# A change to a kernel

A Trainium2 kernel in Tile for eight cores. Each change is traced through the code before it is run; then its result is given, and at the end why.

## The inputs

From the reference program:

~~~python
D_MODEL = 1024
BATCH = 1
SEQ = 1024
DEPTH = 1
D_MIX = D_MODEL
SB_HEADS = 8
HEAD_DIM = 64
SB_WIDTH = SB_HEADS * HEAD_DIM
CONV_GROUPS = 8
CONV_WIDTH = D_MIX - SB_WIDTH
CONV_K = 3
SB_BLOCK = 128
N_KEYS = 128
N_EXPERTS = N_KEYS * N_KEYS
PEER_HEADS = 8
PEER_DK = 256
D_HALF = PEER_DK // 2
PEER_TOPK = 16
PEER_CHUNK = 128
EPS = 1e-6
kernel_name = "hymba_sb_conv_peer_block"
_drawn_inputs = setup_float32
def setup_float32(seed: int = 0) -> dict:
    key = jax.random.key(0)
    ks = jax.random.split(key, 14)
    f32 = jnp.float32
    nrm = lambda k, shape, s: jax.random.normal(k, shape, f32) * s
    gain = lambda k, shape: 1.0 + 0.02 * jax.random.normal(k, shape, f32)
    return {
        "x": jax.random.normal(ks[0], (BATCH, SEQ, D_MODEL), f32),
        "mix_norm_g": gain(ks[1], (DEPTH, D_MODEL)),
        "w_in": nrm(ks[2], (DEPTH, D_MODEL, 3 * SB_WIDTH + 3 * CONV_WIDTH), D_MODEL ** -0.5),
        "conv_w": nrm(ks[3], (DEPTH, CONV_K, CONV_WIDTH), 0.5),
        "conv_b": nrm(ks[4], (DEPTH, CONV_WIDTH), 0.02),
        "attn_out_g": gain(ks[5], (DEPTH, SB_WIDTH)),
        "conv_out_g": gain(ks[6], (DEPTH, CONV_WIDTH)),
        "w_out": nrm(ks[7], (DEPTH, D_MIX, D_MODEL), D_MIX ** -0.5),
        "ffn_norm_g": gain(ks[8], (DEPTH, D_MODEL)),
        "peer_wq": nrm(ks[9], (DEPTH, D_MODEL, PEER_HEADS * PEER_DK), D_MODEL ** -0.5),
        "peer_keys": nrm(ks[10], (DEPTH, 2, PEER_HEADS, N_KEYS, D_HALF), D_HALF ** -0.5),
        "peer_u": nrm(ks[11], (DEPTH, N_EXPERTS, D_MODEL), D_MODEL ** -0.5),
        "peer_v": nrm(ks[12], (DEPTH, N_EXPERTS, D_MODEL), 0.5),
        "final_norm_g": gain(ks[13], (D_MODEL,)),
    }
def setup_float32(seed=0):
    import zlib
    import numpy as np
    out = dict(_drawn_inputs(seed))
    spreads = {}
    factors = {}
    for name, (base, spread) in spreads.items():
        noise = np.random.default_rng([zlib.crc32(name.encode()), seed]).standard_normal(out[name].shape)
        drawn = base * np.exp(spread * noise) if base else spread * noise
        out[name] = __import__('jax').numpy.asarray(drawn.astype(out[name].dtype))
    for name, factor in factors.items():
        out[name] = (out[name] * factor).astype(out[name].dtype)
    return out
def setup_inputs():
    return {k: jnp.asarray(v).astype(jnp.bfloat16) for k, v in setup_float32(0).items()}
~~~

## The kernel

This version passes the check below.

~~~python
import concourse.bass as bass
from concourse import mybir
from concourse.kernels.custom_comms.mesh import tile_mesh_reducescatter_device
ACT = mybir.ActivationFunctionType
OP = mybir.AluOpType
BF = mybir.dt.bfloat16
F32 = mybir.dt.float32
I32 = mybir.dt.int32
AX = mybir.AxisListType
GROUPS = [list(range(8))]
def input_shard_spec():
    return {
        "peer_u": (None, ("core_a", "core_b", "hbm"), None),
        "peer_v": (None, ("core_a", "core_b", "hbm"), None),
    }
def kernel(tc, ins, outs):
    nc = tc.nc
    x_d = ins["x"][0]
    w_in_d = ins["w_in"][0]
    w_out_d = ins["w_out"][0]
    wq_d = ins["peer_wq"][0]
    keys_d = ins["peer_keys"][0]
    u_d = ins["peer_u"][0]
    v_d = ins["peer_v"][0]
    out_d = outs[0][0]
    pid = nc.sync.partition_id()
    def exchange(out_ap, in_ap, stream=None, **pat):
        with tc.collective(replica_groups=GROUPS, shared_outs=[out_ap], sems=1, stream=stream) as cc:
            (recv,) = cc.sems
            inc = cc.remote_dma_broadcast_einops(out_ap, in_ap, remote_sem=recv, **pat)
            cc.wait_inc(recv, inc, acquire=[out_ap])
    pers_cm = tc.sbuf_pool(name="pers", bufs=1)
    pers = pers_cm.__enter__()
    ps_cm = tc.psum_pool(name="psum", bufs=1)
    ps = ps_cm.__enter__()
    def mm_tile(shape=(128, 512), dt=F32):
        return ps.tile(list(shape), dt, name="mm", tag="mm", bufs=3)
    def ut_tile(shape=(128, 8, 128), dt=BF):
        return ps.tile(list(shape), dt, name="ut", tag="ut", bufs=2)
    def av_tile(shape=(128, 512), dt=F32):
        return ps.tile(list(shape), dt, name="av", tag="av", bufs=1)
    def w_tile(shape=(128, 512), dt=F32):
        return ps.tile(list(shape), dt, name="wps", tag="wps", bufs=2)
    def after(inst, target):
        tc.add_manual_dep(inst.ins, target.ins.name, mybir.DependencyInfo(mybir.DependencyClass.Sync, mybir.DependencyReason.DATA), reason="order")
    ut_cm = tc.sbuf_pool(name="utp", bufs=1, side="right")
    utp = ut_cm.__enter__()
    wsrc = pers.tile([128, 512], BF, name="wsrc")
    nc.vector.memset(wsrc[:], 0.0)
    negones = pers.tile([128, 128], BF, name="negones")
    nc.vector.memset(negones[:], -1.0)
    df = pers.tile([128, 128], F32, name="df")
    di = ii = pers.tile([128, 128], I32, name="ii")
    nc.gpsimd.iota(di[:], [[1, 128]], base=0, channel_multiplier=-1)
    nc.vector.tensor_copy(df[:], di[:])
    ident = pers.tile([128, 128], BF, name="ident")
    nc.vector.tensor_single_scalar(ident[:], df[:], 0.0, op=OP.is_equal)
    mhalf = pers.tile([128, 1], F32, name="mhalf")
    nc.vector.memset(mhalf[:], -0.5)
    nc.gpsimd.iota(ii[:], [[1, 128]], base=0, channel_multiplier=0)
    cmask = pers.tile([128, 128], BF, name="cmask")
    negL = pers.tile([128, 128], BF, name="negL")
    half2 = pers.tile([128, 2], BF, name="half2")
    pair = pers.tile([128, 128], F32, name="pair")
    identf = pers.tile([128, 128], F32, name="identf")
    iot = pers.tile([128, 128, 16], BF, name="iot")
    def consts_attention():
        nc.vector.tensor_single_scalar(cmask[:], df[:], 0.0, op=OP.is_gt)
        nc.vector.tensor_scalar(negL[:], df[:], 0.0, -1.0, op0=OP.is_le, op1=OP.mult)
        nc.vector.memset(half2[:], 0.0)
        nc.vector.memset(half2[0:64, 0:1], 1.0)
        nc.vector.memset(half2[64:128, 1:2], 1.0)
    def consts_late(tmp):
        iob = tmp.tile([128, 128], BF, name="iob")
        nc.vector.tensor_copy(iob[:], ii[:])
        nc.vector.tensor_copy(iot[:], iob[:].unsqueeze(2).to_broadcast([128, 128, 16]))
        nc.vector.memset(eps[:], 1e-6)
        pai = tmp.tile([128, 64], I32, name="pai")
        nc.gpsimd.iota(pai[:], [[0, 64]], base=0, channel_multiplier=1)
        nc.vector.tensor_scalar(pai[:], pai[:], 15, 2, op0=OP.bitwise_and, op1=OP.logical_shift_left)
        paf = tmp.tile([128, 64], F32, name="paf")
        iaf = tmp.tile([128, 64], F32, name="iaf")
        nc.vector.tensor_copy(paf[:], pai[:])
        nc.vector.tensor_copy(iaf[:], ii[:, 0:64])
        nc.vector.tensor_tensor(out=paf[:], in0=iaf[:], in1=paf[:], op=OP.subtract)
        for dq in range(4):
            nc.vector.tensor_single_scalar(sel[:, dq, :], paf[:], float(dq), op=OP.is_equal)
        pmi = tmp.tile([64, 64], I32, name="pmi")
        nc.gpsimd.iota(pmi[:], [[0, 64]], base=0, channel_multiplier=1)
        nc.vector.tensor_single_scalar(pmi[:], pmi[:], 2, op=OP.logical_shift_right)
        pmf = tmp.tile([64, 64], F32, name="pmf")
        nc.vector.tensor_copy(pmf[:], pmi[:])
        iof = tmp.tile([64, 64], F32, name="iof")
        nc.vector.tensor_single_scalar(pmi[:], ii[0:64, 0:64], 2, op=OP.logical_shift_right)
        nc.vector.tensor_copy(iof[:], pmi[:])
        nc.vector.tensor_tensor(out=pair4[:], in0=iof[:], in1=pmf[:], op=OP.is_equal)
    def spread_gain(tmp):
        s4i = tmp.tile([4, 64], I32, name="s4i")
        nc.vector.tensor_single_scalar(s4i[:], ii[0:4, 0:64], 3, op=OP.bitwise_and)
        s4f = tmp.tile([4, 64], F32, name="s4f")
        nc.vector.tensor_copy(s4f[:], s4i[:])
        sel4 = tmp.tile([4, 64], BF, name="sel4")
        nc.vector.tensor_scalar(sel4[:], s4f[:], df[0:4, 0:1], 0.0, op0=OP.add, op1=OP.is_equal)
        fgp = w_tile([64, 256])
        nc.tensor.matmul(fgp[:], lhsT=sel4[:], rhs=fraw[:], start=True, stop=True)
        nc.vector.tensor_copy(fg[:], fgp[:])
    UT = utp.tile([128, 16, 8, 128], BF, name="UT")
    xn_all = [utp.tile([128, 8, 8, 64], BF, name=f"xn_all{h}") for h in range(2)]
    xnT = [pers.tile([128, 8, 64], BF, name=f"xnT{h}") for h in range(2)]
    x1 = [pers.tile([128, 512], F32, name=f"x1_{h}") for h in range(2)]
    keysT = pers.tile([128, 16, 128], BF, name="keysT")
    fg = pers.tile([64, 256], BF, name="fg")
    sel = pers.tile([128, 4, 64], BF, name="sel")
    pair4 = pers.tile([64, 64], F32, name="pair4")
    eps = pers.tile([64, 1], F32, name="eps")
    dr_cm = tc.tile_pool(name="dram", bufs=1, space=bass.MemoryType.DRAM)
    dr = dr_cm.__enter__()
    x1d = [dr.tile([64, 1024], F32, name=f"x1d{h}") for h in range(2)]
    gT = pers.tile([128, 24], F32, name="gT")
    cT = pers.tile([128, 4], F32, name="cT")
    def rstd(ms, scale, rows):
        t = pers.tile([128, ms.shape[1]], F32, name="rs_t", tag="rs_t", bufs=4)
        r = pers.tile([128, ms.shape[1]], F32, name="rs_r", tag="rs_r", bufs=4)
        nc.vector.tensor_scalar(t[:rows], ms, scale, 1e-6, op0=OP.mult, op1=OP.add)
        nc.gpsimd.tensor_tensor(out=r[:rows], in0=t[:rows], in1=mhalf[:rows].to_broadcast([rows, ms.shape[1]]), op=OP.pow)
        return r
    mid_cm = tc.sbuf_pool(name="mid", bufs=1)
    mid = mid_cm.__enter__()
    wq = [mid.tile([128, 4, 2048], BF, name=f"wq{k}", offset=16384 * k) for k in range(2)]
    wout = mid.tile([128, 8, 1024], BF, name="wout", offset=32768)
    us_cm = tc.sbuf_pool(name="ustp", bufs=1, side="right", reuse_waits="tile")
    us = us_cm.__enter__()
    fc_cm = tc.sbuf_pool(name="frontC", bufs=1)
    fc = fc_cm.__enter__()
    fa_cm = tc.sbuf_pool(name="frontA", bufs=1)
    fa = fa_cm.__enter__()
    graw = fc.tile([24, 128], BF, name="graw")
    nc.scalar.dma_start(out=graw[0:8, :], in_=ins["mix_norm_g"][0].rearrange("(r f) -> r f", r=8))
    nc.scalar.dma_start(out=graw[8:16, :], in_=ins["ffn_norm_g"][0].rearrange("(r f) -> r f", r=8))
    nc.scalar.dma_start(out=graw[16:24, 0:64], in_=ins["attn_out_g"][0].rearrange("(r f) -> r f", r=8))
    nc.scalar.dma_start(out=graw[16:24, 64:128], in_=ins["conv_out_g"][0].rearrange("(r f) -> r f", r=8))
    fraw = fc.tile([4, 256], BF, name="fraw")
    nc.scalar.dma_start(out=fraw[:], in_=ins["final_norm_g"].rearrange("(q c) -> q c", q=4))
    craw = fc.tile([4, 128], BF, name="craw")
    nc.gpsimd.memset(craw[:], 0.0)
    xt = []
    def load_x(n):
        t = mid.tile([128, 1024], BF, name=f"xt{n}", offset=2048 * n)
        nc.sync.dma_start(out=t[:], in_=x_d[n * 128:(n + 1) * 128, :])
        xt.append(t)
    wS = fa.tile([128, 8, 3, 2, 64], BF, name="wS")
    w_in_v = w_in_d.rearrange("(c p) (s f) -> p c s f", p=128, s=6)
    def load_w(s):
        nc.sync.dma_start(out=wS[:, :, s % 3, s // 3, :], in_=w_in_v[:, :, s, bass.ds(pid * 64, 64)])
    load_x(0)
    load_x(1)
    load_w(0)
    load_w(3)
    load_x(2)
    load_x(3)
    for s in (1, 4, 2, 5):
        load_w(s)
    nc.sync.dma_start(out=craw[0:3, 64:128], in_=ins["conv_w"][0][:, bass.ds(pid * 64, 64)])
    nc.sync.dma_start(out=craw[3:4, 64:128], in_=ins["conv_b"][:, bass.ds(pid * 64, 64)])
    for n in range(4, 8):
        load_x(n)
    selr = fa.tile([8, 4, 128], BF, name="selr")
    u_v = u_d.rearrange("(j e) d -> j e d", e=128)
    ust = []
    def load_u(j):
        t = us.tile([128, 1024], BF, name="ust", tag="ust", bufs=12)
        d = nc.sync.dma_start(out=t[:], in_=u_v[j])
        if j >= 6:
            after(d, sqi[0])
        ust.append(t)
    x_own = []
    for h in range(2):
        t = fc.tile([128, 512], BF, name=f"xown{h}")
        for dh in range(2):
            nc.sync.dma_start(out=t[64 * dh:64 * dh + 64, :], in_=x_d[bass.ds(pid * 64 + 512 * h, 64), dh * 512:(dh + 1) * 512])
        x_own.append(t)
    for r0 in (0, 4):
        for part in range(2):
            nc.sync.dma_start(out=wout[64 * part:64 * part + 64, r0:r0 + 4], in_=w_out_d[512 * part + 64 * r0:512 * part + 64 * r0 + 256, :].rearrange("(r p) d -> p r d", p=64))
    for j in range(6):
        load_u(j)
    kraw = us.tile([128, 16, 128], BF, name="kraw")
    wq_v = wq_d.rearrange("(c p) n -> p c n", p=128)
    def load_wq(c, target):
        after(nc.sync.dma_start(out=wq[c // 4][:, c % 4, :], in_=wq_v[:, c, :]), target)
    def load_rest():
        for j in range(6, 16):
            load_u(j)
        for two in range(2):
            nc.sync.dma_start(out=kraw[:, two::2, :], in_=keys_d[two].rearrange("h n d -> n h d"))
    def ut_group(j, eng="v"):
        tp = ut_tile()
        for c in range(8):
            nc.tensor.transpose(tp[:, c, :], ust[j][:, c * 128:(c + 1) * 128], ident[:])
        if eng == "a":
            nc.scalar.copy(UT[:, j], tp[:])
        else:
            nc.vector.tensor_copy(UT[:, j], tp[:])
    def keys_group(q):
        tp = ut_tile()
        for k in range(8):
            nc.tensor.transpose(tp[:, k, :], kraw[:, q * 8 + k, :], ident[:])
        nc.vector.tensor_copy(keysT[:, q * 8:(q + 1) * 8, :], tp[:])
    ms_cm = tc.manual_schedule(engines={mybir.EngineType.PE, mybir.EngineType.DVE, mybir.EngineType.Activation})
    ms_cm.__enter__()
    def warm(n):
        wt = av_tile()
        for k in range(n):
            nc.tensor.matmul(wt[:], lhsT=negones[:], rhs=wsrc[:], start=True, stop=True)
    def gains():
        gps = ut_tile([128, 24])
        nc.tensor.transpose(gps[:], graw[:], ident[0:24, 0:24])
        nc.vector.tensor_copy(gT[:], gps[:])
    def conv_gains():
        gps = ut_tile([128, 4])
        nc.tensor.transpose(gps[:], craw[:], ident[0:4, 0:4])
        nc.vector.tensor_copy(cT[:], gps[:])
    g_mix, g_ffn, g_out = gT[:, 0:8], gT[:, 8:16], gT[:, 16:24]
    def scale_w(g):
        for c in range(8):
            w = wS[:, c, g]
            if c >= 5:
                nc.scalar.activation(w, w, ACT.Copy, scale=g_mix[:, c:c + 1])
            else:
                nc.vector.tensor_scalar(w, w, g_mix[:, c:c + 1], None, op0=OP.mult)
    xT = mid.tile([128, 8, 1024], BF, name="xT", offset=16384)
    pj = [fc.tile([128, 1024], BF, name=f"pj{g}") for g in range(3)]
    ssq = [fa.tile([128, 4], F32, name=f"ss{th}") for th in range(2)]
    rb = [fa.tile([128, 512], F32, name=f"rb{th}") for th in range(2)]
    def xtr(n, eng="v"):
        tp = ut_tile()
        for c in range(8):
            nc.tensor.transpose(tp[:, c, :], xt[n][:, c * 128:(c + 1) * 128], ident[:])
        (nc.scalar.copy if eng == "a" else nc.vector.tensor_copy)(xT[:, :, n * 128:(n + 1) * 128], tp[:])
    def sqx(n, eng="a"):
        acc = ssq[n // 4][:, n % 4:n % 4 + 1]
        if eng == "a":
            junk = fa.tile([128, 1024], BF, name="junk", tag="junk", bufs=1)
            nc.scalar.activation(junk[:], xt[n][:], ACT.Square, accum_out=acc)
        else:
            junkv = fa.tile([128, 1024], BF, name="junkv", tag="junkv", bufs=1)
            nc.vector.tensor_tensor_reduce(out=junkv[:], in0=xt[n][:], in1=xt[n][:], scale=1.0, scalar=0.0, op0=OP.mult, op1=OP.add, accum_out=acc)
    rrow = {}
    def rows_a(th):
        rrow[th] = rstd(ssq[th][:], 1.0 / 1024, 128)
    def rows_b(th):
        r = rrow[th]
        rhl = fa.tile([128, 8], BF, name="rhl", tag="rhl", bufs=2)
        nc.vector.tensor_copy(rhl[:, 0:4], r[:])
        nc.vector.tensor_tensor(out=rhl[:, 4:8], in0=r[:], in1=rhl[:, 0:4], op=OP.subtract)
        rTp = ut_tile([8, 128])
        nc.tensor.transpose(rTp[:], rhl[:], ident[:])
        rTs = fa.tile([8, 128], BF, name="rTs", tag="rTs", bufs=2)
        nc.vector.tensor_copy(rTs[:], rTp[:])
        rrow[th] = rTs
    def rows_c(th):
        rbp = w_tile()
        for k in range(4):
            nc.tensor.matmul(rbp[:, k * 128:(k + 1) * 128], lhsT=selr[:, k, :], rhs=rrow[th][:], start=True, stop=True)
        nc.scalar.copy(rb[th][:], rbp[:])
    pps = {}
    def proj_mm(th, g, hooks={}):
        sl = slice(th * 512, (th + 1) * 512)
        p = pps[th, g] = mm_tile()
        for c in range(8):
            if c in hooks:
                hooks[c](th)
            nc.tensor.matmul(p[:], lhsT=wS[:, c, g].rearrange("p a b -> p (a b)"), rhs=xT[:, c, sl], start=(c == 0), stop=(c == 7))
    def proj_ev(th, g, part=None):
        sl = slice(th * 512, (th + 1) * 512)
        p = pps[th, g]
        if part == "q":
            nc.vector.scalar_tensor_tensor(qz[0:64, sl], p[0:64], 0.125, rb[th][0:64], op0=OP.mult, op1=OP.mult)
        elif part == "g":
            nc.vector.tensor_tensor(out=pj[0][64:128, sl], in0=p[64:128], in1=rb[th][64:128], op=OP.mult)
        else:
            nc.vector.tensor_tensor(out=pj[g][:, sl], in0=p[:], in1=rb[th][:], op=OP.mult)
    qz = fc.tile([128, 1024], BF, name="qz")
    nc.gpsimd.memset(qz[64:128, :], 0.0)
    vt = fc.tile([128, 8, 2, 64], BF, name="vt")
    def vtr(th):
        vps = ut_tile([128, 4, 64])
        for k in range(4):
            n = 4 * th + k
            nc.tensor.transpose(vps[:, k, :], pj[2][0:64, n * 128:(n + 1) * 128], ident[0:64, 0:64])
        nc.scalar.copy(vt[:, 4 * th:4 * th + 4], vps[:].unsqueeze(2).to_broadcast([128, 4, 2, 64]))
    consts_attention()
    nc.vector.tensor_single_scalar(identf[:], df[:], 0.0, op=OP.is_equal)
    nc.vector.tensor_copy(pair[:], identf[:])
    for po in (0, 64):
        nc.vector.tensor_copy(pair[po:po + 64, 64 - po:128 - po], identf[po:po + 64, po:po + 64])
    seltmp = fa.tile([8, 4], F32, name="seltmp")
    nc.vector.tensor_tensor(out=seltmp[:], in0=identf[0:8, 0:4], in1=identf[0:8, 4:8], op=OP.add)
    nc.vector.tensor_copy(selr[:], seltmp[:].unsqueeze(2).to_broadcast([8, 4, 128]))
    warm(8)
    xtr(0)
    sqx(0)
    xtr(1)
    sqx(1)
    gains()
    scale_w(0)
    warm(1)
    xtr(2)
    sqx(2)
    xtr(3)
    sqx(3)
    warm(1)
    rows_a(0)
    scale_w(1)
    fb_cm = tc.sbuf_pool(name="frontB", bufs=1)
    fb = fb_cm.__enter__()
    send = fb.tile([128, 1024], BF, name="send")
    hi = slice(64, 128)
    u = fb.tile([128, 1026], BF, name="u")
    nc.vector.memset(u[hi, 0:2], 0.0)
    dg = fb.tile([128, 3, 128], BF, name="dg")
    def conv_taps():
        conv_gains()
        for k in range(3):
            nc.vector.tensor_scalar(dg[hi, k, :], ident[hi, :], cT[hi, k:k + 1], None, op0=OP.mult)
    def conv_u(h):
        a, b = 512 * h, 512 * h + 512
        nc.vector.tensor_tensor(out=u[hi, a + 2:b + 2], in0=pj[1][hi, a:b], in1=pj[2][hi, a:b], op=OP.mult)
    def conv_y(h):
        a, b = 512 * h, 512 * h + 512
        yp = w_tile()
        for k in range(3):
            nc.tensor.matmul(yp[:], lhsT=dg[hi, k, :], rhs=u[hi, a + k:b + k], start=(k == 0), stop=(k == 2))
        nc.vector.scalar_tensor_tensor(send[hi, a:b], yp[hi], cT[hi, 3:4], pj[0][hi, a:b], op0=OP.add, op1=OP.mult)
    kT = pj[1]
    sp, S = {}, {}
    def z1(h, *js):
        for j in js:
            z_one(h, j)
    def z_one(h, j):
        nj = 4 * h + 4
        c0 = max(0, 128 * j - 512 * h)
        zp = mm_tile()
        nc.tensor.matmul(zp[:, c0:512], lhsT=kT[:, j * 128:(j + 1) * 128], rhs=qz[:, 512 * h + c0:512 * h + 512], start=True, stop=True)
        s_ = fb.tile([128, 512], BF, name="sp", tag="sp", bufs=8)
        nc.scalar.activation(s_[:, c0:512], zp[:, c0:512], ACT.Softplus)
        diag = j >= 4 * h
        if diag:
            nc.vector.tensor_tensor(out=s_[:, c0:c0 + 128], in0=s_[:, c0:c0 + 128], in1=cmask[:], op=OP.mult)
        sp[h, j] = (s_, c0, diag)
        if j == nj - 1:
            S[h, j - 1] = s_
        elif j > 0:
            prev = S[h, j]
            nxt = fb.tile([128, 512], BF, name="S", tag="S", bufs=6)
            e0 = c0
            if diag:
                e0 = c0 + 128
                nc.vector.tensor_copy(nxt[:, c0:e0], s_[:, c0:e0])
            if e0 < 512:
                nc.vector.tensor_tensor(out=nxt[:, e0:512], in0=prev[:, e0:512], in1=s_[:, e0:512], op=OP.add)
            S[h, j - 1] = nxt
    ats = {}
    def logits(h, j):
        s_, c0, diag = sp[h, j]
        lp = mm_tile()
        nc.tensor.matmul(lp[:, c0:512], lhsT=kT[:, j * 128:(j + 1) * 128], rhs=qz[:, 512 * h + c0:512 * h + 512], start=True, stop=False)
        if j < 4 * h + 3:
            c1 = sp[h, j + 1][1]
            nc.tensor.matmul(lp[:, c1:512], lhsT=negones[:], rhs=S[h, j][:, c1:512], start=False, stop=False)
        nc.tensor.matmul(lp[:, c0:512], lhsT=negL[:], rhs=s_[:, c0:512], start=False, stop=True)
        at = fb.tile([128, 512], BF, name="at", tag="at", bufs=4)
        nc.scalar.activation(at[:, c0:512], lp[:, c0:512], ACT.Exp)
        if diag:
            nc.vector.tensor_tensor(out=at[:, c0:c0 + 128], in0=at[:, c0:c0 + 128], in1=cmask[:], op=OP.min)
        ats[h, j] = at
    avp = {}
    def av(h, j):
        s_, c0, diag = sp[h, j]
        if j == 4 * h + 3:
            avp[h] = av_tile()
            nc.tensor.matmul(avp[h][:], lhsT=negones[:], rhs=wsrc[:], start=True, stop=False)
        nc.tensor.matmul(avp[h][:, c0:512], lhsT=vt[:, j].rearrange("p a b -> p (a b)"), rhs=ats[h, j][:, c0:512], start=False, stop=(j == 0))
    rvs = []
    def exch_o(h):
        nc.vector.tensor_copy(send[0:64, h * 512:(h + 1) * 512], avp[h][0:64])
        rv = fb.tile([128, 8, 64], BF, name="rv", tag="rv", bufs=1)
        exchange(rv[:], send[:, h * 512:(h + 1) * 512], rearrange="R p (S t) -> S p R t")
        rvs.append(rv)
    sqi = []
    ogs = {}
    def ogain(h):
        rv = rvs[h]
        rg = fb.tile([128, 8, 64], BF, name="rg", tag="rg", bufs=1)
        nc.vector.tensor_tensor(out=rg[:], in0=rv[:], in1=g_out.unsqueeze(2).to_broadcast([128, 8, 64]), op=OP.mult)
        sq = fb.tile([128, 8, 64], BF, name="sq", tag="sq", bufs=1)
        sqi.append(nc.vector.tensor_tensor(out=sq[:], in0=rv[:], in1=rv[:], op=OP.mult))
        ogs[h] = rg, sq
    def oproj(h):
        rg, sq = ogs[h]
        sps = ut_tile([128, 2], F32)
        wps = [w_tile() for _ in range(2)]
        for r in range(8):
            for part in range(2):
                rows_ = slice(64 * part, 64 * part + 64)
                for dh in range(2):
                    nc.tensor.matmul(wps[part][64 * dh:64 * dh + 64, :], lhsT=rg[rows_, r, :], rhs=wout[rows_, r, dh * 512:(dh + 1) * 512], start=(r == 0), stop=(r == 7))
            if r == 1:
                for dh in range(2):
                    for r2_ in range(8):
                        nc.tensor.matmul(sps[64 * dh:64 * dh + 64], lhsT=sq[:, r2_, :], rhs=half2[:], start=(r2_ == 0), stop=(r2_ == 7))
        rr = rstd(sps[:], 1.0 / 512, 128)
        acc = x1[h]
        nc.vector.scalar_tensor_tensor(acc[:], wps[0][:], rr[:, 0:1], x_own[h][:], op0=OP.mult, op1=OP.add)
        nc.vector.scalar_tensor_tensor(acc[:], wps[1][:], rr[:, 1:2], acc[:], op0=OP.mult, op1=OP.add)
        for dh in range(2):
            nc.sync.dma_start(out=x1d[h][:, dh * 512:(dh + 1) * 512], in_=acc[64 * dh:64 * dh + 64, :])
    xnf = [fb.tile([128, 512], F32, name="xnf", tag="xnf", bufs=1) for h in range(2)]
    ss2s = {}
    def fnorm_a(h):
        acc = x1[h]
        junk2 = fb.tile([128, 512], BF, name="junk2", tag="junk2", bufs=1)
        ss2 = fb.tile([128, 1], F32, name="ss2", tag="ss2", bufs=2)
        nc.scalar.activation(junk2[:], acc[:], ACT.Square, accum_out=ss2[:])
        ss2s[h] = ss2
    def fnorm(h):
        acc = x1[h]
        ss2 = ss2s[h]
        sp2 = ut_tile([128, 1], F32)
        nc.tensor.matmul(sp2[:], lhsT=pair[:], rhs=ss2[:], start=True, stop=True)
        r2 = rstd(sp2[:], 1.0 / 1024, 128)
        nc.vector.tensor_scalar(xnf[h][:], acc[:], r2[:, 0:1], None, op0=OP.mult)
    def xntr(h):
        tp = ut_tile([128, 4, 128], F32)
        for k in range(4):
            nc.tensor.transpose(tp[:, k, :], xnf[h][:, k * 128:(k + 1) * 128], identf[:])
        i = nc.vector.tensor_tensor(out=xnT[h][:].rearrange("p (dh k) t -> p k dh t", dh=2), in0=tp[:].rearrange("p k (dh t) -> p k dh t", dh=2), in1=g_ffn.rearrange("p (dh k) -> p k dh", dh=2).unsqueeze(3).to_broadcast([128, 4, 2, 64]), op=OP.mult)
        exchange(xn_all[h][:], xnT[h][:], repeat="R p c i -> S p R c i")
        return i
    proj_mm(0, 0)
    def rows_b0(th):
        rows_b(th)
        scale_w(2)
        sqx(4)
    proj_mm(0, 1, {4: rows_b0, 6: rows_c})
    proj_ev(0, 0, "q")
    proj_ev(0, 1)
    xtr(4)
    xtr(5)
    proj_ev(0, 0, "g")
    z1(0, 3, 2, 1, 0)
    logits(0, 3)
    logits(0, 2)
    proj_mm(0, 2)
    spread_gain(fa)
    sqx(5)
    sqx(6)
    conv_taps()
    proj_ev(0, 2)
    conv_u(0)
    logits(0, 1)
    logits(0, 0)
    vtr(0)
    xtr(6)
    xtr(7, "a")
    sqx(7)
    conv_y(0)
    av(0, 3)
    av(0, 2)
    av(0, 1)
    av(0, 0)
    exch_o(0)
    rows_a(1)
    proj_mm(1, 0)
    proj_mm(1, 1, {1: rows_b, 5: rows_c})
    ogain(0)
    ut_group(0)
    proj_ev(1, 0, "q")
    proj_ev(1, 1)
    oproj(0)
    load_rest()
    z1(1, 7, 6)
    ut_group(1, "a")
    proj_ev(1, 0, "g")
    z1(1, 5)
    ut_group(2)
    z1(1, 4)
    fnorm_a(0)
    proj_mm(1, 2)
    proj_ev(1, 2)
    z1(1, 3)
    fnorm(0)
    ut_group(3, "a")
    z1(1, 2)
    ut_group(4)
    z1(1, 1)
    conv_u(1)
    xn_i = xntr(0)
    for c in range(4):
        load_wq(c, xn_i)
    z1(1, 0)
    ut_group(5)
    vtr(1)
    conv_y(1)
    logits(1, 7)
    ut_group(6)
    logits(1, 6)
    ut_group(7)
    logits(1, 5)
    av(1, 7)
    av(1, 6)
    logits(1, 4)
    ut_group(8)
    av(1, 5)
    logits(1, 3)
    ut_group(9)
    av(1, 4)
    logits(1, 2)
    ut_group(10)
    av(1, 3)
    logits(1, 1)
    ut_group(11)
    av(1, 2)
    logits(1, 0)
    ut_group(12)
    av(1, 1)
    ut_group(13)
    av(1, 0)
    exch_o(1)
    ut_group(14, "a")
    ut_group(15)
    keys_group(0)
    keys_group(1)
    us_cm.__exit__(None, None, None)
    gp_cm = tc.sbuf_pool(name="gp", bufs=1, side="right", reuse_waits="tile")
    gp = gp_cm.__enter__()
    G = gp.tile([128, 16, 8, 128], BF, name="G")
    def up(h, j):
        p = mm_tile()
        for c in range(8):
            nc.tensor.matmul(p[:], lhsT=UT[:, j, c, :], rhs=xn_all[h][:, :, c, :], start=(c == 0), stop=(c == 7))
        nc.scalar.activation(G[:, j, 4 * h:4 * h + 4, :].rearrange("p q (r a) -> p r q a", r=8), p[:].rearrange("p (r q a) -> p r q a", r=8, q=4), ACT.Gelu_apprx_tanh)
    up(0, 0)
    ogain(1)
    oproj(1)
    for c in range(4, 8):
        load_wq(c, sqi[1])
    fnorm_a(1)
    up(0, 1)
    up(0, 2)
    fnorm(1)
    up(0, 3)
    xntr(1)
    consts_late(fa)
    up(0, 4)
    up(0, 5)
    fb_cm.__exit__(None, None, None)
    fa_cm.__exit__(None, None, None)
    fc_cm.__exit__(None, None, None)
    gq_cm = tc.sbuf_pool(name="gq", bufs=1, side="right", reuse_waits="tile")
    gq = gq_cm.__enter__()
    qTt = gq.tile([128, 16, 128], BF, name="qTt")
    sc = gq.tile([128, 16, 128], F32, name="sc")
    sci = sc[:].bitcast(I32)
    def qproj(g):
        p = w_tile([128, 4, 128])
        for k in range(4):
            hc = g * 4 + k
            for h in range(2):
                for c in range(8):
                    nc.tensor.matmul(p[:, k, h * 64:(h + 1) * 64], lhsT=wq[c // 4][:, c % 4, hc * 128:(hc + 1) * 128], rhs=xnT[h][:, c, :], start=(c == 0), stop=(c == 7))
        nc.vector.tensor_copy(qTt[:, g * 4:(g + 1) * 4, :], p[:])
    def scores(g):
        p = ut_tile([128, 4, 128], F32)
        for k in range(4):
            hc = g * 4 + k
            nc.tensor.matmul(p[:, k, :], lhsT=qTt[:, hc, :], rhs=keysT[:, hc, :], start=True, stop=True)
        nc.vector.scalar_tensor_tensor(sci[:, g * 4:(g + 1) * 4, :], p[:].bitcast(I32), -128, ii[:].unsqueeze(1).to_broadcast([128, 4, 128]), op0=OP.bitwise_and, op1=OP.bitwise_or)
    qproj(0)
    for g in range(1, 4):
        qproj(g)
        scores(g - 1)
    up(0, 6)
    scores(3)
    ms_cm.__exit__(None, None, None)
    mid_cm.__exit__(None, None, None)
    late_cm = tc.sbuf_pool(name="late", bufs=1, reuse_waits="tile")
    late = late_cm.__enter__()
    V = late.tile([128, 16, 1024], BF, name="V")
    v_v = v_d.rearrange("(j e) d -> e j d", e=128)
    for j in range(0, 16, 4):
        nc.sync.dma_start(out=V[:, j:j + 4, :], in_=v_v[:, j:j + 4, :])
    wrt = [late.tile([128, 8, 16, 32], BF, name="wr", tag="wr", bufs=2) for _ in range(4)]
    rt_cm = tc.sbuf_pool(name="routing", bufs=1, reuse_waits="tile")
    rtp_ = rt_cm.__enter__()
    ws = [rtp_.tile([128, 128, 32], BF, name="ws", tag="ws", bufs=2) for _ in range(4)]
    vals = rtp_.tile([128, 16, 16], F32, name="vals")
    for hc in range(16):
        nc.vector.max(out=vals[:, hc, 0:8], in_=sc[:, hc, :])
        nc.vector.match_replace(out=sc[:, hc, :], in_to_replace=vals[:, hc, 0:8], in_values=sc[:, hc, :], imm_value=-3.0e38)
        nc.vector.max(out=vals[:, hc, 8:16], in_=sc[:, hc, :])
    vv = vals[:].rearrange("p (h two) k -> p h two k", two=2)
    vi = rtp_.tile([128, 16, 16], I32, name="vi")
    nc.vector.tensor_single_scalar(vi[:], vals[:].bitcast(I32), 127, op=OP.bitwise_and)
    viv = vi[:].rearrange("p (h two) k -> p h two k", two=2)
    i1s = rtp_.tile([128, 8, 16], I32, name="i1s")
    nc.vector.tensor_single_scalar(i1s[:], viv[:, :, 0, :], 7, op=OP.logical_shift_left)
    cand = rtp_.tile([128, 8, 16, 16], F32, name="cand")
    ci2 = sc[:].rearrange("p x n -> p (x n)").bitcast(I32)
    ci4 = ci2.rearrange("p (h a b) -> p h a b", h=8, a=16)
    off = rtp_.tile([128, 16], F32, name="off")
    nc.vector.tensor_copy(off[:], vals[:, :, 3])
    vo = rtp_.tile([128, 16, 16], F32, name="vo")
    nc.vector.tensor_tensor(out=vo[:], in0=vals[:], in1=off[:].unsqueeze(2).to_broadcast([128, 16, 16]), op=OP.subtract)
    vov = vo[:].rearrange("p (h two) k -> p h two k", two=2)
    nc.vector.tensor_single_scalar(vov[:, :, 0, :], vov[:, :, 0, :], 1.0 / 64, op=OP.add)
    B4 = [128, 8, 16, 16]
    nc.vector.tensor_tensor(out=cand[:], in0=vov[:, :, 0, :].unsqueeze(3).to_broadcast(B4), in1=vov[:, :, 1, :].unsqueeze(2).to_broadcast(B4), op=OP.add)
    nc.vector.tensor_tensor(out=ci4, in0=i1s[:].unsqueeze(3).to_broadcast(B4), in1=viv[:, :, 1, :].unsqueeze(2).to_broadcast(B4), op=OP.bitwise_or)
    cf = cand[:].rearrange("p h a b -> p (h a b)").bitcast(I32)
    nc.vector.scalar_tensor_tensor(cf, cf, -16384, ci2, op0=OP.bitwise_and, op1=OP.bitwise_or)
    best = rtp_.tile([128, 8, 16], F32, name="best")
    for hh in range(8):
        cv = cand[:, hh].rearrange("p a b -> p (a b)")
        nc.vector.max(out=best[:, hh, 0:8], in_=cv)
        nc.vector.match_replace(out=cv, in_to_replace=best[:, hh, 0:8], in_values=cv, imm_value=-3.0e38)
        nc.vector.max(out=best[:, hh, 8:16], in_=cv)
    bi = best[:].bitcast(I32)
    r1i = rtp_.tile([128, 128], I32, name="r1i")
    r2i = rtp_.tile([128, 128], I32, name="r2i")
    bif = bi.rearrange("p h k -> p (h k)")
    nc.vector.tensor_scalar(r1i[:], bif, 7, 127, op0=OP.logical_shift_right, op1=OP.bitwise_and)
    nc.vector.tensor_single_scalar(r2i[:], bif, 127, op=OP.bitwise_and)
    rt = rtp_.tile([128, 3, 128], BF, name="rt")
    nc.vector.tensor_copy(rt[:, 0, :], r1i[:])
    nc.vector.tensor_copy(rt[:, 1, :], r2i[:])
    ex = rtp_.tile([128, 8, 16], F32, name="ex")
    nc.vector.tensor_tensor(out=ex[:], in0=best[:], in1=best[:, :, 0:1].to_broadcast([128, 8, 16]), op=OP.subtract)
    th_ = rtp_.tile([128, 8, 16], F32, name="th_")
    nc.scalar.activation(th_[:], ex[:], ACT.Tanh, scale=0.5)
    nc.vector.tensor_scalar(ex[:], th_[:], -1.0, 1.0, op0=OP.mult, op1=OP.add)
    nc.vector.reciprocal(ex[:], ex[:])
    nc.vector.scalar_tensor_tensor(ex[:], th_[:], 1.0, ex[:], op0=OP.add, op1=OP.mult)
    sm = rtp_.tile([128, 8], F32, name="sm")
    nc.vector.tensor_reduce(out=sm[:], in_=ex[:], axis=AX.X, op=OP.add)
    nc.vector.reciprocal(sm[:], sm[:])
    nc.vector.tensor_tensor(out=rt[:, 2, :].rearrange("p (h k) -> p h k", h=8), in0=ex[:], in1=sm[:].unsqueeze(2).to_broadcast([128, 8, 16]), op=OP.mult)
    rtp = ut_tile([128, 3, 128])
    for k in range(3):
        nc.tensor.transpose(rtp[:, k, :], rt[:, k, :], ident[:])
    rT = rtp_.tile([128, 3, 128], BF, name="rT")
    nc.vector.tensor_copy(rT[:], rtp[:])
    wr = []
    for q in range(4):
        for t16 in range(2):
            o2 = rtp_.tile([128, 128, 16], BF, name="o2", tag="o2", bufs=2)
            o1 = rtp_.tile([128, 128, 16], BF, name="o1", tag="o1", bufs=2)
            tsl = slice(q * 32 + t16 * 16, q * 32 + t16 * 16 + 16)
            col = lambda k: rT[:, k, tsl].unsqueeze(1).to_broadcast([128, 128, 16])
            nc.vector.tensor_tensor(out=o2[:], in0=iot[:], in1=col(1), op=OP.is_equal)
            nc.vector.tensor_tensor(out=o1[:], in0=iot[:], in1=col(0), op=OP.is_equal)
            nc.vector.tensor_tensor(out=o1[:], in0=o1[:], in1=col(2), op=OP.mult)
            for t4 in range(4):
                wp = w_tile([128, 4, 128])
                for k in range(4):
                    nc.tensor.matmul(wp[:, k, :], lhsT=o2[:, :, t4 * 4 + k], rhs=o1[:, :, t4 * 4 + k], start=True, stop=True)
                tb = t16 * 16 + t4 * 4
                nc.scalar.copy(ws[q][:, :, tb:tb + 4].rearrange("p i t -> p t i"), wp[:])
        wrq = wrt[q]
        exchange(wrq[:].rearrange("p r j t -> p r (j t)"), ws[q][:].rearrange("p (s j) t -> p s (j t)", s=8), rearrange="R p S x -> S p R x")
        wr.append(wrq)
    rt_cm.__exit__(None, None, None)
    for h in range(2):
        for j in range(16):
            if h or j > 6:
                up(h, j)
    def gate(pc):
        q, o = pc // 2, (pc % 2) * 16
        g3 = G[:, :, pc, :].rearrange("p j (r a) -> p j r a", r=8)
        nc.vector.tensor_tensor(out=g3, in0=g3, in1=wr[q][:, :, :, o:o + 16].rearrange("p r j a -> p j r a"), op=OP.mult)
    for pc in range(4):
        gate(pc)
    gq_cm.__exit__(None, None, None)
    tail_cm = tc.sbuf_pool(name="tail", bufs=1, side="right", reuse_waits="tile")
    tail = tail_cm.__enter__()
    og_cm = tc.sbuf_pool(name="ogp", bufs=1, reuse_waits="tile")
    ogp = og_cm.__enter__()
    xqs = {}
    def load_x1(pc):
        h, pp = pc // 4, pc % 4
        xqs[pc] = tail.tile([64, 256], F32, name="x1q", tag="x1q", bufs=2)
        nc.sync.dma_start(out=xqs[pc][:], in_=x1d[h][16 * pp:16 * pp + 16, :].rearrange("t (q c) -> (t q) c", q=4))
    rps, pbs, stores = {}, {}, []
    def down(pc, dh, between=None):
        if dh == 0:
            pbs[pc] = tail.tile([128, 1024], BF, name="pb", tag="pb", bufs=3)
        pb = pbs[pc]
        dp = mm_tile()
        for j in range(16):
            if j == 7 and between:
                between()
            nc.tensor.matmul(dp[:], lhsT=G[:, j, pc, :], rhs=V[:, j, dh * 512:(dh + 1) * 512], start=(j == 0), stop=(j == 15))
        o = 512 * dh
        if pc == 7 and dh == 1:
            nc.scalar.copy(pb[:, o:o + 256], dp[:, 0:256])
            pbs["end"] = nc.vector.tensor_copy(pb[:, o + 256:o + 512], dp[:, 256:512])
        elif dh == 0:
            nc.scalar.copy(pb[:, 0:512], dp[:])
        else:
            nc.vector.tensor_copy(pb[:, 512:1024], dp[:])
    def spread(pc):
        rps[pc] = tail.tile([64, 256], BF, name="rp", tag="rp", bufs=2)
        tile_mesh_reducescatter_device(tc, rps[pc][:], pbs[pc][:], "R (S a) (q c) -> S (a q) c", {"q": 4}, replica_groups=GROUPS)
    def spread_half(pc, dh):
        if dh == 0:
            rps[pc] = tail.tile([128, 1024], BF, name="rl", tag="rl", bufs=1)
        sl = slice(512 * dh, 512 * dh + 512)
        exchange(rps[pc][:, sl], pbs[pc][:, sl], rearrange="R (S a) d -> S (R a) d")
    sss = {}
    def finish_a(pc):
        xq = xqs[pc]
        add = rps[pc]
        if pc == 7:
            add = av_tile([64, 256])
            for dq in range(4):
                nc.tensor.matmul(add[:], lhsT=sel[:, dq, :], rhs=rps[pc][:, dq * 256:(dq + 1) * 256], start=(dq == 0), stop=(dq == 3))
        nc.vector.tensor_tensor(out=xq[:], in0=add[:], in1=xq[:], op=OP.add)
        junk3 = tail.tile([64, 256], BF, name="junk3", tag="junk3", bufs=1)
        ss3 = tail.tile([64, 1], F32, name="ss3", tag="ss3", bufs=2)
        nc.scalar.activation(junk3[:], xq[:], ACT.Square, accum_out=ss3[:])
        sss[pc] = ss3
    def finish_b(pc):
        h, pp = pc // 4, pc % 4
        ss3 = sss[pc]
        sp3 = ut_tile([64, 1], F32)
        nc.tensor.matmul(sp3[:], lhsT=pair4[:], rhs=ss3[:], start=True, stop=True)
        r3 = tail.tile([64, 1], F32, name="r3", tag="r3", bufs=2)
        nc.scalar.activation(r3[:], sp3[:], ACT.Sqrt, scale=1.0 / 1024, bias=eps[:])
        nc.vector.reciprocal(r3[:], r3[:])
        ob = tail.tile([64, 256], BF, name="ob", tag="ob", bufs=2)
        nc.vector.scalar_tensor_tensor(ob[:], xqs[pc][:], r3[:, 0:1], fg[:], op0=OP.mult, op1=OP.mult)
        og = ogp.tile([64, 8, 256], BF, name="og", tag="og", bufs=2)
        exchange(og[:], ob[:], "out", repeat="R p d -> S p R d")
        o_v = out_d.rearrange("(h r i) (q d) -> h i q r d", h=2, r=8, q=4)
        def store():
            return nc.sync.dma_start(out=o_v[h, 16 * pp:16 * pp + 16].rearrange("i q r d -> (i q) r d"), in_=og[:])
        if pc == 6:
            stores.append(store)
        else:
            store()
    ET = mybir.EngineType
    with tc.manual_schedule(engines={ET.PE, ET.DVE, ET.Activation}):
        load_x1(0)
        warm_r = tail.tile([64, 1], F32, name="warm_r")
        nc.scalar.activation(warm_r[:], eps[:], ACT.Sqrt)
        down(0, 0)
        down(0, 1)
        spread(0)
        for pc in range(1, 8):
            if pc in (1, 2, 3, 4):
                gate(pc + 3)
            load_x1(pc)
            down(pc, 0)
            finish_a(pc - 1)
            if pc == 7:
                spread_half(7, 0)
            down(pc, 1, lambda: finish_b(pc - 1))
            if pc == 7:
                spread_half(7, 1)
                after(stores[0](), pbs["end"])
            else:
                spread(pc)
        finish_a(7)
        finish_b(7)
    og_cm.__exit__(None, None, None)
    late_cm.__exit__(None, None, None)
    tail_cm.__exit__(None, None, None)
    gp_cm.__exit__(None, None, None)
    ut_cm.__exit__(None, None, None)
    ps_cm.__exit__(None, None, None)
    dr_cm.__exit__(None, None, None)
    pers_cm.__exit__(None, None, None)
~~~

## The check

Each version is built for the chip and then run in the instruction-level simulator with its race detector on. The run must end, and the outputs must be finite and agree with the reference within bounds. A version can fail by a data race, a semaphore race, a deadlock, NaN or inf, wrong values, a read of memory that it has not written, or a refusal by the build. The simulator fills memory that was never written with NaN and refuses most reads of bytes that still belong to an earlier tile. Tile gives a tile its slot at its first write; tiles of one tag take their slots in the order in which the code first writes them, while other ready work may be reordered; a deadlock over slots is found when the kernel is built. The race detector takes semaphore waits and drains, with what follows from them, as order. Queue order serves between TensorE's matmuls and transposes, except in the row-tile case below; on another engine it does not order a compute instruction's write after an earlier compute instruction's read, whatever the distance. It also counts as data races, when nothing orders them, two engines on one PSUM bank and 32-partition quadrant, reads included; two matmuls from different row tiles of one tiling mode into one bank and quadrant; and two Pool instructions in which different Q7 cores both read or both write the same 16 partitions, the cores being counted from each operand's start partition. A wait on an engine's compute instruction covers its earlier compute instructions. Most reads of SBUF or PSUM bytes last written under another tensor's name are refused, padding included.

## Change 1, to the kernel above

~~~diff
--- before.py
+++ after.py
@@ -152,7 +152,9 @@
     w_in_v = w_in_d.rearrange("(c p) (s f) -> p c s f", p=128, s=6)
     def load_w(s):
         nc.sync.dma_start(out=wS[:, :, s % 3, s // 3, :], in_=w_in_v[:, :, s, bass.ds(pid * 64, 64)])
+    xo = mid.tile([64, 1024], BF, name="xo", offset=26624)
     load_x(0)
+    nc.sync.dma_start(out=xo[:], in_=x_d[bass.ds(pid * 64 + 512, 64), :])
     load_x(1)
     load_w(0)
     load_w(3)
@@ -162,8 +164,6 @@
         load_w(s)
     nc.sync.dma_start(out=craw[0:3, 64:128], in_=ins["conv_w"][0][:, bass.ds(pid * 64, 64)])
     nc.sync.dma_start(out=craw[3:4, 64:128], in_=ins["conv_b"][:, bass.ds(pid * 64, 64)])
-    for n in range(4, 8):
-        load_x(n)
     selr = fa.tile([8, 4, 128], BF, name="selr")
     u_v = u_d.rearrange("(j e) d -> j e d", e=128)
     ust = []
@@ -228,9 +228,10 @@
                 nc.scalar.activation(w, w, ACT.Copy, scale=g_mix[:, c:c + 1])
             else:
                 nc.vector.tensor_scalar(w, w, g_mix[:, c:c + 1], None, op0=OP.mult)
-    xT = mid.tile([128, 8, 1024], BF, name="xT", offset=16384)
+    xT = mid.tile([128, 8, 512], BF, name="xT", offset=8192)
+    xa = mid.tile([128, 8, 10, 64], BF, name="xa", offset=16384)
     pj = [fc.tile([128, 1024], BF, name=f"pj{g}") for g in range(3)]
-    ssq = [fa.tile([128, 4], F32, name=f"ss{th}") for th in range(2)]
+    ssq = [fa.tile([128, 4], F32, name="ss0"), fa.tile([64, 1], F32, name="ss1")]
     rb = [fa.tile([128, 512], F32, name=f"rb{th}") for th in range(2)]
     def xtr(n, eng="v"):
         tp = ut_tile()
@@ -248,6 +249,33 @@
     rrow = {}
     def rows_a(th):
         rrow[th] = rstd(ssq[th][:], 1.0 / 1024, 128)
+    pay = mid.tile([128, 10, 64], BF, name="pay", offset=30720)
+    own = {}
+    def own_a():
+        junkv = mid.tile([64, 1024], BF, name="junkv", offset=28672)
+        nc.vector.tensor_tensor_reduce(out=junkv[:], in0=xo[:], in1=xo[:], scale=1.0, scalar=0.0, op0=OP.mult, op1=OP.add, accum_out=ssq[1][:])
+        own["r"] = rstd(ssq[1][:], 1.0 / 1024, 64)
+        own["tp"] = ut_tile([128, 8, 64])
+        for c in range(8):
+            nc.tensor.transpose(own["tp"][:, c, :], xo[:, c * 128:(c + 1) * 128], ident[0:64, 0:64])
+    def own_b():
+        nc.vector.tensor_copy(pay[:, 0:8, :], own["tp"][:])
+        r = own["r"]
+        rh = fa.tile([64, 2], F32, name="rh")
+        rhb = fa.tile([64, 1], BF, name="rhb")
+        nc.vector.tensor_copy(rhb[:], r[0:64])
+        nc.vector.tensor_copy(rh[:, 0:1], rhb[:])
+        nc.vector.tensor_tensor(out=rh[:, 1:2], in0=r[0:64], in1=rh[:, 0:1], op=OP.subtract)
+        own["dg"] = fa.tile([64, 2, 64], BF, name="dgr")
+        for k in range(2):
+            nc.vector.tensor_scalar(own["dg"][:, k, :], ident[0:64, 0:64], rh[:, k:k + 1], -1.0, op0=OP.mult, op1=OP.mult)
+    def own_c(th=None):
+        bp = w_tile([128, 2, 64])
+        nc.tensor.matmul(bp[:].rearrange("p a b -> p (a b)"), lhsT=negones[0:64, :], rhs=own["dg"][:].rearrange("p a b -> p (a b)"), start=True, stop=True)
+        nc.vector.tensor_copy(pay[:, 8:10, :], bp[:])
+        exchange(xa[:], pay[:], repeat="R p c t -> S p R c t")
+    def rows_own():
+        nc.vector.tensor_tensor(out=rb[1][:].rearrange("p (r t) -> p r t", r=8), in0=xa[:, :, 8, :], in1=xa[:, :, 9, :], op=OP.add)
     def rows_b(th):
         r = rrow[th]
         rhl = fa.tile([128, 8], BF, name="rhl", tag="rhl", bufs=2)
@@ -270,7 +298,7 @@
         for c in range(8):
             if c in hooks:
                 hooks[c](th)
-            nc.tensor.matmul(p[:], lhsT=wS[:, c, g].rearrange("p a b -> p (a b)"), rhs=xT[:, c, sl], start=(c == 0), stop=(c == 7))
+            nc.tensor.matmul(p[:], lhsT=wS[:, c, g].rearrange("p a b -> p (a b)"), rhs=xa[:, :, c, :] if th else xT[:, c, :], start=(c == 0), stop=(c == 7))
     def proj_ev(th, g, part=None):
         sl = slice(th * 512, (th + 1) * 512)
         p = pps[th, g]
@@ -297,7 +325,8 @@
     seltmp = fa.tile([8, 4], F32, name="seltmp")
     nc.vector.tensor_tensor(out=seltmp[:], in0=identf[0:8, 0:4], in1=identf[0:8, 4:8], op=OP.add)
     nc.vector.tensor_copy(selr[:], seltmp[:].unsqueeze(2).to_broadcast([8, 4, 128]))
-    warm(8)
+    warm(7)
+    own_a()
     xtr(0)
     sqx(0)
     xtr(1)
@@ -437,51 +466,44 @@
         i = nc.vector.tensor_tensor(out=xnT[h][:].rearrange("p (dh k) t -> p k dh t", dh=2), in0=tp[:].rearrange("p k (dh t) -> p k dh t", dh=2), in1=g_ffn.rearrange("p (dh k) -> p k dh", dh=2).unsqueeze(3).to_broadcast([128, 4, 2, 64]), op=OP.mult)
         exchange(xn_all[h][:], xnT[h][:], repeat="R p c i -> S p R c i")
         return i
+    own_b()
     proj_mm(0, 0)
     def rows_b0(th):
         rows_b(th)
         scale_w(2)
-        sqx(4)
-    proj_mm(0, 1, {4: rows_b0, 6: rows_c})
+    proj_mm(0, 1, {2: own_c, 4: rows_b0, 6: rows_c})
     proj_ev(0, 0, "q")
     proj_ev(0, 1)
-    xtr(4)
-    xtr(5)
     proj_ev(0, 0, "g")
     z1(0, 3, 2, 1, 0)
     logits(0, 3)
     logits(0, 2)
     proj_mm(0, 2)
     spread_gain(fa)
-    sqx(5)
-    sqx(6)
     conv_taps()
     proj_ev(0, 2)
     conv_u(0)
     logits(0, 1)
     logits(0, 0)
     vtr(0)
-    xtr(6)
-    xtr(7, "a")
-    sqx(7)
     conv_y(0)
     av(0, 3)
     av(0, 2)
     av(0, 1)
     av(0, 0)
     exch_o(0)
-    rows_a(1)
+    rows_own()
     proj_mm(1, 0)
-    proj_mm(1, 1, {1: rows_b, 5: rows_c})
+    proj_ev(1, 0, "q")
+    proj_ev(1, 0, "g")
+    proj_mm(1, 1)
     ogain(0)
+    proj_ev(1, 1)
     ut_group(0)
-    proj_ev(1, 0, "q")
-    proj_ev(1, 1)
     oproj(0)
     load_rest()
     z1(1, 7, 6)
     ut_group(1, "a")
-    proj_ev(1, 0, "g")
     z1(1, 5)
     ut_group(2)
     z1(1, 4)
~~~

### Trace

1. The hunks, in order.
   - Hunk 1: adds `xo` [64,1024] BF in `mid` at 26624, with a sync DMA from row `pid*64+512`.
   - Hunk 2: drops the loads of `xt[4..7]`.
   - Hunk 3: `xT` shrinks to [128,8,512] at 8192. `xa` [128,8,10,64] is new at 16384. `ssq[1]` becomes [64,1].
   - Hunk 4: adds `pay` at 30720 and `own_a`, `own_b`, `own_c`, `rows_own`. They use one `ut` tile, one `w` tile, one `rs_t`/`rs_r` pair, the `fa` tiles `rh`, `rhb`, `dgr`, and one more collective.
   - Hunk 5: the projection's moving operand is `xa[:, :, c, :]` for th=1, else `xT[:, c, :]`.
   - Hunk 6: `warm(7)` and `own_a()`.
   - Hunk 7: `own_b`, the hook `2: own_c`, `rows_own`; drops `xtr`/`sqx` for 4..7 and `rows_a/b/c(1)`; moves the th=1 evictions.

2. Do the hand-placed `mid` tiles overlap while live? `xt[0..3]` take 0–8192. `xT` is 8·512·2 = 8192 bytes, so 8192–16384. `xa` is 8·10·64·2 = 10240, ending at 26624. `xo` ends at 28672, `junkv` at 30720, and `pay` (1280 bytes) at 32000. `wout` starts at 32768. The early tiles are disjoint from one another.

3. They do lie under `wq`. `wq[0]` (0–16384) covers `xt` and `xT`. Its first write follows `xn_i`, in `xntr(0)`, and `xT`'s last reader, `proj_mm(0, 2)`, stands earlier. `wq[1]` covers `xa`, `xo`, `junkv` and `pay`; its loads are traced after `sqi[1]`, well after `proj_mm(1, 2)`. Slots go at first write and the releases depend on all accessors, among them the remote DMA's read of `pay`. No cycle: none of those readers needs `wq`.

4. Is anything left reading `xt[4]` or above? The remaining calls are `xtr(0..3)` and `sqx(0..3)`; `ssq[n // 4]` is only `ssq[0]`. `rows_b` runs for th=0 alone, where `r` has 4 columns. `proj_mm(0, g)` reads 512 columns, and n=3 writes columns 384–511, so all are written.

5. `own_a`, slots. `own["tp"]` takes a `ut` slot before `xtr(0)` and is freed only by the first line of `own_b`, after `xtr(3)`. Between them `xtr(0)`, `xtr(1)`, `gains`, `xtr(2)`, `xtr(3)` each want a slot of `bufs=2`. Were slots strictly rotated, `xtr(1)` would wait for `own_b`, which is behind `xtr(1)`'s own copy on DVE: a deadlock. Are they rotated? In the earlier program `proj_mm(1,0)`, `proj_mm(1,1)`, `z1(1,7)`, `z1(1,6)` take `mm` tiles from three slots while `proj_ev(1, 0, "g")` comes after `z1(1, 7, 6)`. Rotation would have hung there, since the DVE multiply of z 6 precedes that eviction. Allocation is from a free pool, so the five tiles share the other slot, each evicted before the next. No cycle.

6. `own_a`, operands. The transposes read `xo[:, c*128:...]` [64,128] against `ident[0:64, 0:64]` and give [128,64] bf16, unit step, even length, 1024 bytes in one bank. `tensor_tensor_reduce` takes two SBUF inputs starting at partition 0 and an F32 `accum_out`; the call form was written in `sqx` but not taken there, so the builder's view of it is a small unknown. Its bf16 `out` is junk; the sum goes to F32.

7. `rstd(ssq[1][:], 1.0 / 1024, 64)`: `t[:64]` and `r[:64]` are [64,1], and `mhalf[:64].to_broadcast([64, 1])` fits. The Pool `pow` starts at partition 0 with 64 rows, so core k works on partitions 16k; it shares no partition with the `qz` memset at 64–127, and against the other `pow` calls the cores match. `rs_r` has four slots and two are live here.

8. `own_b`: `rhb` is bf16 of r, `rh[:,0]` its F32 copy, `rh[:,1]` = r − hi. `dgr[k]` = ident·rh·(−1), with a pointer scalar and an immediate, both legal. All 64 rows and both k are written before the matmul.

9. `own_c`: `negones[0:64]` against `dgr` [64,128] gives Σ(−1)(−rh[t]) = rh[t] on all 128 partitions, signs right. It uses its own `w` bank inside the paused group of `proj_mm(0,1)`, whose `mm` bank its `start=True` cannot clear. `rows_c`'s `rbp` at c=6 gets the other slot, or this one after the copy. `pay[:, 8:10]` holds hi exactly and lo rounded; `pay[:, 0:8]` came from `own_b`. All ten columns are written before the send. The hook passes `th`, which `own_c(th=None)` accepts.

10. The exchange: `"R p c t -> S p R c t"` with [128,10,64] into [128,8,10,64] gives 640 elements per rank, shape-consistent. `shared_outs` names `xa`, and `wait_inc` acquires all of it before readers. Does any core wait in a ring? The send depends only on local x, `ident` and Pool work, and every core issues it before `exch_o(0)`; `rows_own` comes later on DVE. The order is the same on all cores.

11. Token order: rank r sent rows 512+64r+t, and the moving operand `xa[:, :, c, :]` runs r then t, so column 64r+t is token 512+64r+t. `rows_own` writes `rb[1]` viewed as (r t), all 512 columns, hi+lo in F32. The k dimension is c·128+p, matching `wS`. The scale from `g_mix` was applied to all three weight groups by then, group 2 in `rows_b0`.

12. Evictions: q, then g, read `pps[1,0]`; `proj_ev(1, 1)` follows `ogain(0)` on DVE, and `z1(1, ...)` and `conv_u(1)` come afterwards. `pj[0]`'s gate half is written earlier than before. DVE waiting for `rv` in `ogain` blocks nothing that the peers need, as their `exch_o(0)` is before it.

13. Space at the tightest moment, with G open beside the front pools: pers 20192, utp 49152, mid 49152, fc 13312, fa about 16416, fb 29536, G 32768, in all 210528 bytes. The additions are `rh` 32, `rhb` 32, `dgr` 256, giving 210848 against about 208 KiB usable (the Trainium skill's SBUF page). Roughly 2 KB remain.

14. Weighing. No fault was followed to an end. The riskiest new access is the remote write of `xa`, with `pay` and `xa` later overlaid by `wq[1]`; it is closed by `cc.wait_inc(recv, inc, acquire=[out_ap])` and by the release of both tiles before the `load_wq` writes after `sqi[1]`. Remaining doubts are the newly exercised `tensor_tensor_reduce` and the long-held `ut` slot. The forecast is a pass.

Verdict before the run: it passes the check (chance of passing: 80 in 100).

### Result

The version passed the check.

## Why change 1 passed

A near version read memory that it had not written, or went out of bounds:

~~~text
concourse.bass_interp.WorkerFailure: Worker process crashed during simulation: 1 (exit code 1), 2 (exit code 1), 3 (exit code 1), 4 (exit code 1), 5 (exit code 1), 6 (exit code 1), 7 (exit code 1), 8 (exit code 1)
Worker 1 raised RuntimeError: Attempt to read data for sbuf tensor qz_221 (id: 64) accessed memory that's partially uninitialized
(The other workers' errors are in this exception's `raised`, and on stderr.)
~~~

From that version to this one:

~~~diff
--- before.py
+++ after.py
@@ -495,5 +495,6 @@
     rows_own()
     proj_mm(1, 0)
-    proj_ev(1, 0)
+    proj_ev(1, 0, "q")
+    proj_ev(1, 0, "g")
     proj_mm(1, 1)
     ogain(0)
~~~

The change moves the evictions of the second token half, and `qz` is a buffer that they must complete. `nc.gpsimd.memset(qz[64:128, :], 0.0)` fills partitions 64 to 127. Partitions 0 to 63 of columns 512 to 1023 have a single writer, the `part == "q"` branch of `proj_ev(1, 0, "q")`, which writes `qz[0:64, sl]`. `z_one(1, j)` and `logits(1, j)` then read `qz` on all 128 partitions.

The near version called `proj_ev(1, 0)`. With `part=None` the code takes the last branch, `pj[g][:, sl]` with g = 0, so `qz[0:64, 512:1024]` has no writer at all. Its message says that a read of `qz_221` was "partially uninitialized"; the memset half explains "partially". The message names the tensor but not the reading instruction. Likely it is the first `z1(1, ...)` matmul.

In the passing version `proj_ev(1, 0, "q")` fills those bytes, and `proj_ev(1, 0, "g")` fills `pj[0][64:128, sl]`, which `conv_y(1)` reads. Both stand before `z1(1, 7, 6)`. The rule, that memory must be written before it is read, comes from the check and the message. The simulator's pass settles nothing about the chip.

The trace in hindsight. The forecast was right. Step 12 touches the deciding place with "q, then g, read `pps[1,0]`", but of what the two evictions write it names only `pj[0]`'s gate half, not that the "q" call is the sole writer of `qz[0:64, 512:1024]`; step 14 ranked `xa` as the riskiest access instead.

Step 10 is false in "depends only on local x, `ident` and Pool work". `own_c` also reads `negones[0:64, :]`, and as the hook at c = 2 it follows `proj_mm(0, 0)` on TensorE, so `wS` and `xT` come first. All of these are local, so they add no wait on another core, and its conclusion stands.

The byte sum in step 13 recounts to 210848, leaving about 2,000. Its "tightest moment" is false: while `routing` is open, pers 20192, utp 49152, G 32768, gq 12288, late 49152 and routing 48736 make 212288, leaving about 500. The change adds nothing there, so the conclusion about space stands. The result settles both doubts of step 14: `tensor_tensor_reduce` built and ran, and the long-held `ut` slot caused no deadlock.

To carry over. When evictions with a part argument are reordered or merged, list for each destination slice which branch writes it, and check that every slice a later matmul reads on all partitions still has a writer.
